# A change to a kernel

A Trainium2 kernel in Tile for eight cores. Each change is traced through the code before it is run; then its result is given, and at the end why.

## The inputs

From the reference program:

~~~python
D_MODEL = 1024
BATCH = 1
SEQ = 512
DEPTH = 1
D_MIX = D_MODEL
D_ATTN = D_MIX // 2
D_LRU = D_MIX - D_ATTN
HEAD_DIM = 64
N_ATTN_HEADS = D_ATTN // HEAD_DIM
N_LRU_BLOCKS = 8
LRU_BLOCK = D_LRU // N_LRU_BLOCKS
CONV_WIDTH = 4
LRU_C = 8.0
Q_BLOCK = 128
N_GROUPS = 4
EXPERTS_PER_GROUP = 4
N_EXPERTS = N_GROUPS * EXPERTS_PER_GROUP
TOP_K_IN_GROUP = 2
D_EXPERT = D_MODEL // 2
LN_EPS = 1e-5
RMS_EPS = 1e-6
NEG_INF = -1e30
DEEPNORM_ALPHA = (2.0 * DEPTH) ** 0.25
DEEPNORM_BETA = (8.0 * DEPTH) ** -0.25
D_IN = 3 * D_ATTN + N_ATTN_HEADS + 2 * D_LRU
kernel_name = "fox_rglru_hmoe_adaln_deepnorm_block"
_first_inputs = setup_float32
_narrow_inputs = setup_float32
~~~

The reference program's inputs, by name, type and shape, before any split over the cores:

~~~text
x: bfloat16 [1, 512, 1024]
c: bfloat16 [1, 1024]
w_ada: bfloat16 [1, 1024, 6144]
b_ada: bfloat16 [1, 6144]
w_in: bfloat16 [1, 1024, 2568]
b_f: bfloat16 [1, 8]
conv_w: bfloat16 [1, 4, 512]
conv_b: bfloat16 [1, 512]
w_rg: bfloat16 [1, 8, 64, 64]
b_rg: bfloat16 [1, 512]
w_ig: bfloat16 [1, 8, 64, 64]
b_ig: bfloat16 [1, 512]
lru_lambda: bfloat16 [1, 512]
g_attn: bfloat16 [1, 512]
g_lru: bfloat16 [1, 512]
w_out: bfloat16 [1, 1024, 1024]
ln1_g: bfloat16 [1, 1024]
ln1_b: bfloat16 [1, 1024]
w_grp: bfloat16 [1, 1024, 4]
b_grp: bfloat16 [1, 4]
w_exp: bfloat16 [1, 1024, 16]
b_exp: bfloat16 [1, 16]
w_e_gate: bfloat16 [1, 16, 1024, 512]
w_e_up: bfloat16 [1, 16, 1024, 512]
w_e_down: bfloat16 [1, 16, 512, 1024]
ln2_g: bfloat16 [1, 1024]
ln2_b: bfloat16 [1, 1024]
~~~

## The kernel

This version passes the check below. Parts that the changes do not touch are left out, as marked.

~~~python
import concourse.bass as bass
import concourse.tile as tile
from concourse import mybir
AF = mybir.ActivationFunctionType
OP = mybir.AluOpType
AX = mybir.AxisListType
F32 = mybir.dt.float32
BF = mybir.dt.bfloat16
ALPHA = 2.0 ** 0.25
EPS_Y = 1e-5 / 2.0 ** 0.5
C8 = ("core_a", "core_b", "hbm")
GROUPS = [list(range(8))]
def input_shard_spec():
    return {
        "c": (None, C8),
        "w_ada": (None, C8, None),
        "b_f": (None, C8),
        "conv_w": (None, None, C8),
        "conv_b": (None, C8),
        "w_rg": (None, C8, None, None),
        "b_rg": (None, C8),
        "w_ig": (None, C8, None, None),
# ... lines 23 to 30 left out
def kernel(tc, ins, outs):
# ... lines 32 to 34 left out
    V, S, G, T = nc.vector, nc.scalar, nc.gpsimd, nc.tensor
    E = mybir.EngineType
    NS = 7
# ... lines 38 to 42 left out
    ):
        cnt = [0]
        def t(shape, dt=F32, name=None, pool=sb, tag=None):
            cnt[0] += 1
            name = name or f"t{cnt[0]}"
            return pool.tile(shape, dt, name=name, tag=tag or name)
        def pf(name):
            return psp.tile([128, 512], F32, name=name, tag="ps")
        def pb(name):
            return psp.tile([128, 1024], BF, name=name, tag="ps")
        L = slice(64, 128)
        modr = t([128, 8, 16], F32, "modr")
        modr2 = t([32, 1024], BF, "modr2")
# ... lines 56 to 58 left out
        xTa = t([128, 8, NS * 128], BF, "xTa")
# ... lines 60 to 66 left out
        wada = t([128, 2048], BF, "wada")
# ... lines 68 to 75 left out
        row1 = t([1, 128], F32, "row1")
        V.memset(row1[:], 1.0)
        epsr = t([1, 2, 2], F32, "epsr")
# ... lines 79 to 84 left out
        S.activation(out=dum2[:], in_=dum[:], func=AF.Silu)
        identf = t([128, 128], F32, "identf")
        G.memset(identf[:], 1.0)
        G.affine_select(out=identf[:], in_=identf[:], pattern=[[-1, 128]], compare_op=OP.is_equal, fill=0.0, base=0, channel_multiplier=1)
        def small(name, shape, sl, src):
            tl = t(shape, BF, name)
            G.dma_start(out=tl[sl], in_=src)
            return tl
        def col64(name, key):
            return small(name, [128, 1], L, ins[key].rearrange("o (p k) -> p (o k)", k=1))
        lam = col64("lam", "lru_lambda")
# ... lines 96 to 102 left out
        ident = t([128, 128], BF, "ident")
        V.tensor_copy(out=ident[:], in_=identf[:])
        bada2 = t([128, 1024], BF, "bada2")
        V.memset(bada2[:], 0.0)
        J = t([128, 2, 64], F32, "J")
        V.tensor_scalar(out=J[:, 0], in0=identf[:, 0:64], scalar1=0.5, scalar2=None, op0=OP.mult)
        V.scalar_tensor_tensor(out=J[:, 0], in0=identf[:, 64:128], scalar=0.5, in1=J[:, 0], op0=OP.mult, op1=OP.add)
        V.tensor_copy(out=J[:, 1], in_=J[:, 0])
        JQ = t([128, 4, 32], F32, "JQ")
        f32_ = t([128, 32], F32, "f32_")
        V.tensor_reduce(out=f32_[:], in_=identf[:].rearrange("p (q c) -> p c q", c=32), axis=AX.X, op=OP.add)
        V.tensor_scalar(out=JQ[:], in0=f32_[:].unsqueeze(1).to_broadcast([128, 4, 32]), scalar1=0.25, scalar2=None, op0=OP.mult)
        f16 = t([128, 16], F32, "f16")
        V.tensor_reduce(out=f16[:], in_=identf[:].rearrange("p (r i) -> p i r", i=16), axis=AX.X, op=OP.add)
        E32 = t([128, 2, 16], BF, "E32")
        V.tensor_copy(out=E32[:], in_=f16[:].unsqueeze(1).to_broadcast([128, 2, 16]))
        ER = t([128, 8, 2, 16], BF, "ER")
# ... lines 120 to 122 left out
        V.tensor_reduce(out=f4[:], in_=identf[0:32, 0:32].rearrange("p (r v) -> p v r", v=4), axis=AX.X, op=OP.add)
        sel = t([32, 2, 128], BF, "sel")
# ... lines 125 to 132 left out
        on128 = t([128, 128], BF, "on128")
        V.memset(on128[:], 1.0)
        with tc.collective(replica_groups=GROUPS,
                           shared_outs=[modr[:], modr2[:], mixr[:], uc[:], cba[:], xTa[:], xres[:], ya[:], og[:]], sems=24) as cc:
            sem = cc.sems
            def exchange(k, dst, src, repeat=None, rearrange=None):
                return cc.remote_dma_broadcast_einops(dst, src, remote_sem=sem[k], repeat=repeat, rearrange=rearrange)
            def arrive(k, n, dst):
                cc.wait_inc(sem[k], n, acquire=[dst])
            scc = t([128, 1], BF, "scc")
# ... lines 143 to 161 left out
            for i in range(4):
                nc.sync.dma_start(out=wb[i][:], in_=ins["w_ada"][0, :, 2048 + i * 1024:3072 + i * 1024])
            nc.sync.dma_start(out=bada2[0:128:32, :], in_=ins["b_ada"][0, 2048:6144].rearrange("(i f) -> i f", i=4))
            wo = t([128, 8, 1024], BF, "wo")
            nc.sync.dma_start(out=wo[0:64], in_=ins["w_out"][0, 0:512].rearrange("(r p) n -> p r n", p=64))
            nc.sync.dma_start(out=wo[64:128], in_=ins["w_out"][0, 512:1024].rearrange("(r p) n -> p r n", p=64))
            xo = t([128, 512], BF, "xo")
            for h in range(2):
                for a in range(4):
                    p0 = h * 64 + a * 16
                    nc.sync.dma_start(out=xo[p0:p0 + 16, :],
                                      in_=ins["x"][0, bass.ds(pid * 16 + a * 128, 16), h * 512:(h + 1) * 512])
            def rowb(name, key, n, nq):
                w = 1024 // nq
                tl = t([nq * n, w], BF, name)
                for h in range(nq):
                    nc.sync.dma_start(out=tl[h * n:(h + 1) * n, :],
                                      in_=ins[key][0:1, h * w:(h + 1) * w].to_broadcast([n, w]))
                return tl
# ... lines 181 to 190 left out
            wd = t([128, 8, 1024], BF, "wd")
            def load_gu(g):
                for u, key in enumerate(("w_e_gate", "w_e_up")):
                    nc.sync.dma_start(out=wgu[:, g, u * 4:u * 4 + 4],
                                      in_=ins[key][0, g * 4:g * 4 + 4].rearrange("e (p r) n -> p e r n", r=8))
            load_gu(0)
            def warm(n):
                pw = pf("pw")
                for _ in range(n):
                    T.matmul(pw[:], lhsT=ident[:], rhs=wada[:, 0:512], start=True, stop=True)
            warm(9)
            xnT = t([128, 8, 512], BF, "xnT")
            st = t([128, 4, 2, 6], F32, "st")
            mv = t([128, 4, 2], F32, "mv")
            rs = t([128, 4], F32, "rs")
            def xstats(i):
                for h in range(2):
                    V.bn_stats(out=st[:, i, h, :], in_=xt[i][:, h * 512:(h + 1) * 512])
                V.bn_aggr(out=mv[:, i, :], in_=st[:, i])
                V.tensor_scalar(out=rs[:, i:i + 1], in0=mv[:, i, 1:2], scalar1=1e-5, scalar2=None, op0=OP.add)
                G.tensor_tensor(out=rs[:, i:i + 1], in0=rs[:, i:i + 1], in1=nhalf[:, 0:1], op=OP.pow)
            def xtr(i):
                xn = t([128, 1024], BF, f"xn{i}", tag=("tr", "ty")[i % 2])
                V.tensor_scalar(out=xn[:], in0=xt[i][:], scalar1=mv[:, i, 0:1], scalar2=rs[:, i:i + 1], op0=OP.subtract, op1=OP.mult)
                pT = pb("pT")
                for k in range(8):
                    T.transpose(pT[:, k * 128:(k + 1) * 128], xn[:, k * 128:(k + 1) * 128], ident[:])
                if i != 3:
                    warm(2)
                (V.tensor_copy if i == 3 else S.copy)(out=xnT[:, :, i * 128:(i + 1) * 128], in_=pT[:].rearrange("p (k n) -> p k n", k=8))
            def xstats_act(i):
                a1 = t([128, 4], F32, "a1")
                jk = t([128, 1024], BF, "jk", tag="gt_f")
                S.activation(out=jk[:], in_=xt[i][:], func=AF.Identity, accum_out=a1[:, 0:1])
                V.tensor_scalar(out=a1[:, 1:2], in0=a1[:, 0:1], scalar1=-1.0 / 1024, scalar2=None, op0=OP.mult)
                V.tensor_scalar(out=mv[:, i, 0:1], in0=a1[:, 0:1], scalar1=1.0 / 1024, scalar2=None, op0=OP.mult)
                S.activation(out=jk[:], in_=xt[i][:], func=AF.Square, bias=a1[:, 1:2], accum_out=a1[:, 2:3])
                return a1
# ... lines 229 to 257 left out
            UO = UOx[:, 1:513]
# ... lines 259 to 280 left out
            for hh in range(2):
# ... lines 282 to 285 left out
                V.scalar_tensor_tensor(out=bada2[:, hh * 512:(hh + 1) * 512], in0=bada2[:, hh * 512:(hh + 1) * 512], scalar=0.125,
                                       in1=psR[:], op0=OP.mult, op1=OP.add)
            n1 = exchange(1, modr2[:], bada2[0:128:32, :], repeat="R i f -> S (R i) f")
            G.memset(wd[:, 0, 0:2], 0.0)
            nc.sync.dma_start(out=wd[:], in_=ins["w_e_down"][0].rearrange("(q e) k n -> (e k) q n", e=2))
            load_gu(1)
            arrive(1, n1, modr2[:])
            psB = pf("psB")
            for k in range(8):
                T.matmul(psB[:, 64:129], lhsT=shb[:, k:k + 1].to_broadcast([128, 128]), rhs=win[:, k, 256:321], start=(k == 0), stop=(k == 7))
# ... lines 296 to 338 left out
            V.tensor_scalar(out=kT[:], in0=p2[0:64, :], scalar1=bq[0:64, 1:2], scalar2=None, op0=OP.add)
            S.activation(out=gl[L], in_=p2[L, :], func=AF.Gelu_apprx_tanh, bias=bq[L, 1:2])
            S.activation(out=ti[L], in_=pi[L, :], func=AF.Tanh, scale=0.5, bias=hb[L, 1:2])
            S.activation(out=aa[L], in_=tr[L], func=AF.Exp, scale=spc[L, 1:2], bias=spc[L, 1:2])
            iot = t([128, NS * 128], mybir.dt.float16, "iot")
            G.iota(iot[:], pattern=[[1, NS * 128]], base=0, channel_multiplier=0, allow_small_or_imprecise_dtypes=True)
            T4 = t([128, 4], F32, "T4")
            G.iota(T4[:], pattern=[[128, 4]], base=0, channel_multiplier=0, allow_small_or_imprecise_dtypes=True)
# ... lines 347 to 355 left out
            V.memset(nb[:], 0.0)
            def rowall(v, name, evict, tag):
                r_ = t([128, 1024], BF, name, tag=tag)
                for h in range(2):
                    p = pf("pm")
                    T.matmul(p[:], lhsT=sel[:, v, :], rhs=modr2[:, h * 512:(h + 1) * 512], start=True, stop=True)
                    if evict is V:
                        V.tensor_scalar(out=r_[:, h * 512:(h + 1) * 512], in0=p[:], scalar1=1.0, scalar2=1.0 / ALPHA, op0=OP.add, op1=OP.mult)
                    else:
                        S.activation(out=r_[:, h * 512:(h + 1) * 512], in_=p[:], func=AF.Copy, scale=1.0 / ALPHA, bias=1.0 / ALPHA)
                return r_
            def rowown(v, name, add, tag):
                p = pf("pm")
                for h in range(2):
                    T.matmul(p[:], lhsT=selh[:, v, h, :], rhs=modr2[:, h * 512:(h + 1) * 512], start=(h == 0), stop=(h == 1))
                r_ = t([128, 512], F32, name, tag=tag)
                S.activation(out=r_[:], in_=p[:], func=AF.Copy, bias=add)
                return r_
            nms, pls = [], []
            def att_qk(i):
                n = (i + 1) * 128
                pl = pf("pl")
                T.matmul(pl[:, 0:n], lhsT=qT[:, i * 128:n], rhs=kT[:, 0:n], start=True, stop=False, skip_group_check=True)
                T.matmul(pl[:, i * 128:n], lhsT=ident[:], rhs=mask[:], start=False, stop=False, skip_group_check=True)
                for j in range(i + 1):
                    for z in range(2):
                        T.matmul(pl[:, j * 128:n], lhsT=spb[:, z, j:j + 1].to_broadcast([128, 128]), rhs=UO[:, 0:n - j * 128],
                                 start=False, stop=(j == i and z == 1), skip_group_check=True)
                pls.append(pl)
            def att_max(i):
                n = (i + 1) * 128
                nm = t([128, 4], F32, f"nm{i}")
                V.tensor_reduce(out=nm[:, 0:1], in_=pls[i][:, 0:n], axis=AX.X, op=OP.max)
                V.tensor_scalar(out=nm[:, 1:2], in0=nm[:, 0:1], scalar1=-1.0, scalar2=None, op0=OP.mult)
                nms.append(nm)
            pes = t([128, 4, 512], BF, "pes", tag="wp")
            def att_exp(i):
                n = (i + 1) * 128
                S.activation(out=pes[:, i, 0:n], in_=pls[i][:, 0:n], func=AF.Exp, bias=nms[i][:, 1:2], accum_out=nms[i][:, 2:3])
            pTs = t([128, 4, 512], BF, "pTs", tag="wada")
            po = []
            mix = t([128, 4, 66], F32, "mix")
            mixb = mix[:].bitcast(BF)
            def att_tr(i):
                n = (i + 1) * 128
                pt = pb("pt")
                for j in range(i + 1):
                    T.transpose(pt[:, j * 128:(j + 1) * 128], pes[:, i, j * 128:(j + 1) * 128], ident[:])
                V.tensor_copy(out=pTs[:, 0:i + 1, i * 128:n], in_=pt[:, 0:n].rearrange("p (j q) -> p j q", q=128))
                V.reciprocal(out=nms[i][:, 3:4], in_=nms[i][:, 2:3])
            def att_pv(i):
                n = (i + 1) * 128
                for j in range(i + 1):
                    T.matmul(po[0][:, i * 64:(i + 1) * 64], lhsT=pTs[:, j, i * 128:n], rhs=vb[:, j, :], start=(j == 0), stop=(j == i))
                junk = t([128, 64], BF, "junk", pool=wk)
                S.activation(out=junk[:], in_=po[0][:, i * 64:(i + 1) * 64], func=AF.Square, scale=nms[i][:, 3:4], accum_out=mix[:, i, 64:65])
                V.scalar_tensor_tensor(out=mixb[:, i, 0:64], in0=po[0][:, i * 64:(i + 1) * 64], scalar=nms[i][:, 3:4], in1=gB[:, 0:64], op0=OP.mult, op1=OP.mult)
            for i in range(4):
                att_qk(i)
            att_max(0)
            att_max(1)
            a2 = t([128, 512], F32, "a2", tag="tr")
            V.tensor_mul(out=a2[L], in0=aa[L], in1=aa[L])
            V.scalar_tensor_tensor(out=a2[L], in0=a2[L], scalar=1.0, in1=ty[L], op0=OP.add, op1=OP.mult)
            att_exp(0)
            att_exp(1)
            att_max(2)
            att_exp(2)
            att_max(3)
            att_exp(3)
            V.scalar_tensor_tensor(out=ti[L], in0=ti[L], scalar=1.0, in1=xcb[L], op0=OP.add, op1=OP.mult)
            sq = t([128, 512], F32, "sq", tag="ty")
            S.activation(out=sq[L], in_=a2[L], func=AF.Sqrt, scale=0.25)
            po.append(pf("po"))
            att_tr(0)
            att_tr(1)
            gt1 = rowall(0, "gt1", V, "x0")
            for r in range(5):
                G.tensor_tensor(out=wo[:, r, :], in0=wo[:, r, :], in1=gt1[:], op=OP.mult)
            V.tensor_mul(out=ti[L], in0=ti[L], in1=sq[L])
            V.tensor_tensor_scan(out=hs[L], data0=aa[L], data1=ti[L], initial=0.0, op0=OP.mult, op1=OP.add)
            att_pv(0)
            att_pv(1)
            att_tr(2)
            lo = t([128, 512], BF, "lo", tag="xcb")
            V.tensor_mul(out=lo[L], in0=hs[L], in1=gl[L])
            plo = pb("plo")
            att_tr(3)
            att_pv(2)
            for a in range(4):
                T.transpose(plo[:, a * 64:(a + 1) * 64], lo[L, a * 128:(a + 1) * 128], ident[L, 64:128])
            plv = plo[:, 0:256].rearrange("p (a n) -> p a n", a=4)
            V.tensor_tensor(out=mixb[:, :, 64:128], in0=plv, in1=gB[:, 64:128].unsqueeze(1).to_broadcast([128, 4, 64]), op=OP.mult)
            for a in range(4):
                junk = t([128, 64], BF, "junk", pool=wk)
                S.activation(out=junk[:], in_=plv[:, a], func=AF.Square, accum_out=mix[:, a, 65:66])
            att_pv(3)
            n2 = exchange(2, mixr[:], mix[:].rearrange("p a n -> p (a n)"), rearrange="R (S i) f -> S (R i) f")
            G.memset(wgu[:, 2, 0, 0, 0:2], 0.0)
            load_gu(2)
            load_gu(3)
            l2g, l2b = rowb("l2g", "ln2_g", 32, 4), rowb("l2b", "ln2_b", 32, 4)
            arrive(2, n2, mixr[:])
            shf = rowown(0, "shf", 0.0, "x1")
            sc1f = rowown(1, "sc1f", 1.0, "x2")
            gtf = rowall(1, "gtf", V, "x3")
            py = pf("py")
            T.matmul(py[:], lhsT=ident[:], rhs=xo[:], start=True, stop=False, skip_group_check=True)
            for r in range(5, 8):
                V.tensor_tensor(out=wo[:, r, :], in0=wo[:, r, :], in1=gt1[:], op=OP.mult)
            G.tensor_copy(out=wr[:, :, 0:4], in_=wrg_[:])
            G.tensor_copy(out=wr[:, :, 4:20], in_=wre_[:])
# ... lines 468 to 471 left out
            D = t([128, 2, 4, 16], F32, "D")
# ... lines 473 to 490 left out
            for r in range(8):
                for h in range(2):
                    T.matmul(py[64 * h:64 * h + 64, :], lhsT=mixs[:, r].rearrange("p a i -> p (a i)"), rhs=wo[:, r, h * 512:(h + 1) * 512],
                             start=False, stop=(r == 7), skip_group_check=True)
            def norm_a(src):
                s6 = t([128, 6], F32, "s6", pool=wk)
                V.bn_stats(out=s6[:], in_=src)
                m2 = t([128, 3], F32, "m2", pool=wk)
                V.bn_aggr(out=m2[:, 0:2], in_=s6[:])
                return m2
            def norm_pairs(src, e_, gain, bias, o, view=None):
                m2 = norm_a(src)
                pj = pf("pj")
# ... lines 504 to 534 left out
            lgt = t([64, 20], F32, "lgt")
            V.tensor_add(out=lgt[:], in0=prt[0:64, 0:20], in1=br[:])
            sm = t([64, 8], F32, "sm")
            V.tensor_reduce(out=sm[:, 0:1], in_=lgt[:, 0:4], axis=AX.X, op=OP.max)
            V.tensor_scalar(out=sm[:, 1:2], in0=sm[:, 0:1], scalar1=-1.0, scalar2=None, op0=OP.mult)
            eg = t([64, 4], F32, "eg")
            S.activation(out=eg[:], in_=lgt[:, 0:4], func=AF.Exp, bias=sm[:, 1:2], accum_out=sm[:, 2:3])
            eq = t([64, 4], F32, "eq")
            V.tensor_scalar(out=eq[:], in0=lgt[:, 0:4], scalar1=sm[:, 0:1], scalar2=None, op0=OP.is_ge)
            run = t([64, 5], F32, "run")
            V.memset(run[:], 0.0)
            V.tensor_tensor_scan(out=run[:, 1:5], data0=eq[:], data1=eq[:], initial=0.0, op0=OP.max, op1=OP.max)
            rt = t([64, 8], BF, "rt")
            oh = t([64, 4], F32, "oh")
            V.tensor_sub(out=oh[:], in0=run[:, 1:5], in1=run[:, 0:4])
            V.tensor_copy(out=rt[:, 4:8], in_=oh[:])
            le = t([64, 4, 4], F32, "le")
            V.tensor_tensor(out=le[:], in0=lgt[:, 4:20].rearrange("p (g e) -> p e g", g=4),
                            in1=oh[:].unsqueeze(1).to_broadcast([64, 4, 4]), op=OP.mult)
            l8 = t([64, 8], F32, "l8")
            V.memset(l8[:], -1e30)
            V.tensor_reduce(out=l8[:, 0:4], in_=le[:], axis=AX.X, op=OP.add)
            top = t([64, 8], F32, "top")
            V.max(out=top[:], in_=l8[:])
            V.tensor_scalar(out=sm[:, 3:4], in0=top[:, 0:1], scalar1=-1.0, scalar2=None, op0=OP.mult)
            ex = t([64, 4], F32, "ex")
            S.activation(out=ex[:], in_=l8[:, 0:4], func=AF.Exp, bias=sm[:, 3:4])
            S.activation(out=sm[:, 4:5], in_=top[:, 1:2], func=AF.Exp, bias=sm[:, 3:4])
            S.activation(out=dum2[:], in_=dum[:], func=AF.Silu)
            V.tensor_scalar(out=sm[:, 4:5], in0=sm[:, 4:5], scalar1=1.0, scalar2=sm[:, 2:3], op0=OP.add, op1=OP.mult)
            V.reciprocal(out=sm[:, 5:6], in_=sm[:, 4:5])
            mk = t([64, 4], F32, "mk")
            V.tensor_scalar(out=mk[:], in0=l8[:, 0:4], scalar1=top[:, 1:2], scalar2=sm[:, 5:6], op0=OP.is_ge, op1=OP.mult)
            V.tensor_mul(out=rt[:, 0:4], in0=ex[:], in1=mk[:])
            n4 = 0
            for a in range(4):
                n4 += exchange(4, cba[:, a, :], rt[a * 16:(a + 1) * 16, :], repeat="R i e -> S (R i) e")
# ... lines 572 to 590 left out
            pos = t([128, 4], F32, "pos")
            V.tensor_reduce(out=pos[:], in_=pq[:], axis=AX.X, op=OP.add)
            P = t([128, 4, NS * 128], BF, "P", tag="xnT")
            for c0, c1 in ((0, 256), (256, NS * 128)):
                for a in range(4):
                    V.tensor_scalar(out=P[:, a, c0:c1], in0=iot[:, c0:c1], scalar1=pos[:, a:a + 1], scalar2=None, op0=OP.is_equal)
            gf = t([128, NS, 4], F32, "gf")
            V.tensor_tensor(out=gf[:], in0=se[:, 1:5].unsqueeze(1).to_broadcast([128, NS, 4]), in1=J7[:], op=OP.is_le)
# ... lines 599 to 601 left out
            V.tensor_scalar(out=gi[:, 0:NS], in0=gs[:], scalar1=3.0, scalar2=None, op0=OP.min)
            V.tensor_copy(out=meta[:, :, 0:4], in_=cba[:, :, 0:4])
            xg = t([128, NS * 128], BF, "xg", tag="x1")
            for k, (c0, c1) in enumerate(((0, 256), (256, 512), (512, NS * 128))):
                pX = pf("pX")
                for a in range(4):
                    T.matmul(pX[:, 0:c1 - c0], lhsT=uc[:, a, 0].rearrange("p h f -> p (h f)"), rhs=P[:, a, c0:c1], start=(a == 0), stop=(a == 3))
                if k == 0:
                    S.copy(out=xg[:, 0:128], in_=pX[:, 0:128])
                    nx0 = exchange(5, xTa[:, :, 0:128], xg[:, 0:128], repeat="R p n -> S p R n")
                    S.copy(out=xg[:, 128:256], in_=pX[:, 128:256])
                    nx1 = exchange(6, xTa[:, :, 128:256], xg[:, 128:256], repeat="R p n -> S p R n")
                else:
                    S.copy(out=xg[:, c0:c1], in_=pX[:, 0:c1 - c0])
                    n = exchange(6 + k, xTa[:, :, c0:c1], xg[:, c0:c1], repeat="R p n -> S p R n")
                    if k == 1:
                        nx2 = n
                    else:
                        nx3 = n
            pm7 = pf("pm7")
            for j in range(NS):
                for a in range(4):
# ... lines 624 to 627 left out
            V.scalar_tensor_tensor(out=ix[:], in0=csl[:, :, 6], scalar=-4096.0, in1=csl[:, :, 4], op0=OP.mult, op1=OP.add)
            idx = t([128, 8], mybir.dt.uint32, "idx")
            V.scalar_tensor_tensor(out=idx[:, 0:NS], in0=ix[:], scalar=4096.0, in1=csl[:, :, 5], op0=OP.add, op1=OP.add)
            arrive(5, nx0, xTa[:, :, 0:128])
            arrive(6, nx1, xTa[:, :, 128:256])
            arrive(7, nx2, xTa[:, :, 256:512])
            arrive(8, nx3, xTa[:, :, 512:NS * 128])
            regs = {}
            hs_, pzs, m2s = {}, {}, {}
            def m_gu(j):
                g = T.value_load(gi[0:1, j:j + 1], min_val=0, max_val=3)
                regs[j] = g
                pg = pf("pg")
                for r in range(8):
                    T.matmul(pg[:], lhsT=xTa[:, r, j * 128:(j + 1) * 128], rhs=wgu[:, bass.ds(g, 1), :, r, :].rearrange("p g u n -> p (g u) n"),
                             start=(r == 0), stop=(r == 7))
                sg = t([128, 256], BF, "sg", pool=wk)
                S.activation(out=sg[:], in_=pg[:, 0:256], func=AF.Silu)
                s2 = t([128, 256], BF, "s2", pool=wk)
                V.tensor_tensor(out=s2[:].rearrange("p (e n) -> p e n", e=4), in0=sg[:].rearrange("p (e n) -> p e n", e=4),
                                in1=csl[:, j, 0:4].unsqueeze(2).to_broadcast([128, 4, 64]), op=OP.mult)
                hh = t([128, 256], BF, "hh", pool=wk)
                V.tensor_mul(out=hh[:], in0=s2[:], in1=pg[:, 256:512])
                hs_[j] = hh
            hTs = {}
            def m_t(j):
                p = pb("pht")
                for q in range(2):
                    T.transpose(p[:, q * 128:(q + 1) * 128], hs_[j][:, q * 128:(q + 1) * 128], ident[:])
                hT = t([128, 2, 128], BF, "hT", pool=wk)
                S.copy(out=hT[:].rearrange("p q n -> p (q n)"), in_=p[:, 0:256])
                hTs[j] = hT
            def m_d(j):
                hT = hTs[j]
                yp = t([128, 1024], BF, f"yp{j}", tag=("win", "wp")[j % 2])
                wdv = wd[:].rearrange("p (g q) n -> p g q n", q=2)
                for h in range(2):
                    pd = pf("pd")
                    for q in range(2):
                        T.matmul(pd[:], lhsT=hT[:, q, :], rhs=wdv[:, bass.ds(regs[j], 1), q, h * 512:(h + 1) * 512].rearrange("p g n -> p (g n)"),
                                 start=(q == 0), stop=(q == 1))
                    S.copy(out=yp[:, h * 512:(h + 1) * 512], in_=pd[:])
                n = exchange(10 + j, ya[:, j, :], yp[:], rearrange="R (S i) f -> S (R i) f")
                arrive(10 + j, n, ya[:, j, :])
            def m_f1(j):
                pz = pf("pz")
                for q in range(4):
                    T.matmul(pz[32 * q:32 * q + 32, 0:256], lhsT=E32[:].rearrange("p a i -> p (a i)"), rhs=ya[:, j, q * 256:(q + 1) * 256],
                             start=True, stop=False, tile_position=(0, 32 * q), skip_group_check=True)
                for r4 in range(4):
                    for q in range(4):
                        h, r = q // 2, (q % 2) * 4 + r4
                        T.matmul(pz[32 * q:32 * q + 32, r4 * 64:(r4 + 1) * 64], lhsT=ER[:, r].rearrange("p a i -> p (a i)"),
                                 rhs=xres[:, j * 128 + h * 64:j * 128 + (h + 1) * 64],
                                 start=False, stop=(r4 == 3), tile_position=(0, 32 * q), skip_group_check=True)
                pzs[j] = pz
                m2 = norm_a(pz[:, 0:256])
                V.scalar_tensor_tensor(out=m2[:, 1:2], in0=m2[:, 0:1], scalar=m2[:, 0:1], in1=m2[:, 1:2], op0=OP.mult, op1=OP.add)
                m2s[j] = m2
            def m_f2(j):
                src, m2 = pzs[j][:, 0:256], m2s[j]
                pj = pf("pj")
                T.matmul(pj[:, 0:2], lhsT=row1[:], rhs=epsr[:, 0, :], start=True, stop=False, skip_group_check=True)
                T.matmul(pj[:, 0:2], lhsT=JQ[:].rearrange("p a b -> p (a b)"), rhs=m2[:, 0:2], start=False, stop=True, skip_group_check=True)
                q = t([128, 4], F32, "q4", pool=wk)
                V.tensor_copy(out=q[:, 0:1], in_=pj[:, 0:1])
                V.tensor_mul(out=q[:, 1:2], in0=q[:, 0:1], in1=q[:, 0:1])
                V.tensor_sub(out=q[:, 1:2], in0=pj[:, 1:2], in1=q[:, 1:2])
                G.tensor_tensor(out=q[:, 2:3], in0=q[:, 1:2], in1=nhalf[:, 0:1], op=OP.pow)
                tm = t([128, 256], F32, "tmz", pool=wk)
                V.scalar_tensor_tensor(out=tm[:], in0=src, scalar=q[:, 0:1], in1=l2g[:], op0=OP.subtract, op1=OP.mult)
                zb = t([128, 256], BF, "zb", pool=wk)
                V.scalar_tensor_tensor(out=zb[:], in0=tm[:], scalar=q[:, 2:3], in1=l2b[:], op0=OP.mult, op1=OP.add)
                n = 0
                for z in range(4):
                    n += exchange(17 + j, og[:, j, z * 256:(z + 1) * 256], zb[32 * z:32 * z + 16, :], repeat="R i f -> S (R i) f")
                arrive(17 + j, n, og[:, j, :])
            def m_out(j):
                G.indirect_dma_start(out=out[0], out_offset=bass.IndirectOffsetOnAxis(ap=idx[:, j:j + 1], axis=0),
                                     in_=og[:, j, :], in_offset=None, bounds_check=511, oob_is_err=False)
            m_gu(0)
            m_gu(1)
            m_t(0)
            xs = t([128, NS * 128], BF, "xs", tag="x2")
            for j0, j1 in ((0, 4), (4, NS)):
                pR = pf("pR")
# ... lines 714 to 717 left out
                V.tensor_copy(out=xs[:, j0 * 128:j1 * 128], in_=pR[:, 0:(j1 - j0) * 128])
            nr = exchange(9, xres[:], xs[:], rearrange="R (S i) f -> S (R i) f")
            arrive(9, nr, xres[:])
            m_d(0)
            for j in range(2, NS):
                m_gu(j)
                if j >= 4:
                    m_f2(j - 4)
                m_t(j - 1)
                if j >= 3:
                    m_f1(j - 3)
                m_d(j - 1)
                if j >= 5:
                    m_out(j - 5)
            m_t(NS - 1)
            m_f1(NS - 3)
            m_d(NS - 1)
            m_f2(NS - 4)
            m_out(NS - 5)
            m_f2(NS - 3)
            m_f1(NS - 2)
            m_f2(NS - 2)
            m_out(NS - 4)
            m_f1(NS - 1)
            m_f2(NS - 1)
            for j in range(NS - 3, NS):
                m_out(j)
~~~

## The check

Each version is built for the chip and then run in the instruction-level simulator with its race detector on. The run must end, and the outputs must be finite and agree with the reference within bounds. A version can fail by a data race, a semaphore race, a deadlock, NaN or inf, wrong values, a read of memory that it has not written, or a refusal by the build. The simulator fills memory that was never written with NaN and refuses most reads of bytes that still belong to an earlier tile. Tile gives a tile its slot at its first write; tiles of one tag take their slots in the order in which the code first writes them, while other ready work may be reordered; a deadlock over slots is found when the kernel is built.

## Change 1, to the kernel above

~~~diff
--- before.py
+++ after.py
@@ -162,9 +162,6 @@
             for i in range(4):
                 nc.sync.dma_start(out=wb[i][:], in_=ins["w_ada"][0, :, 2048 + i * 1024:3072 + i * 1024])
             nc.sync.dma_start(out=bada2[0:128:32, :], in_=ins["b_ada"][0, 2048:6144].rearrange("(i f) -> i f", i=4))
-            wo = t([128, 8, 1024], BF, "wo")
-            nc.sync.dma_start(out=wo[0:64], in_=ins["w_out"][0, 0:512].rearrange("(r p) n -> p r n", p=64))
-            nc.sync.dma_start(out=wo[64:128], in_=ins["w_out"][0, 512:1024].rearrange("(r p) n -> p r n", p=64))
             xo = t([128, 512], BF, "xo")
             for h in range(2):
                 for a in range(4):
@@ -193,11 +190,10 @@
                 for u, key in enumerate(("w_e_gate", "w_e_up")):
                     nc.sync.dma_start(out=wgu[:, g, u * 4:u * 4 + 4],
                                       in_=ins[key][0, g * 4:g * 4 + 4].rearrange("e (p r) n -> p e r n", r=8))
-            load_gu(0)
-            def warm(n):
+            def warm(n, src=None):
                 pw = pf("pw")
                 for _ in range(n):
-                    T.matmul(pw[:], lhsT=ident[:], rhs=wada[:, 0:512], start=True, stop=True)
+                    T.matmul(pw[:], lhsT=ident[:], rhs=src or wada[:, 0:512], start=True, stop=True)
             warm(9)
             xnT = t([128, 8, 512], BF, "xnT")
             st = t([128, 4, 2, 6], F32, "st")
@@ -286,9 +282,12 @@
                 V.scalar_tensor_tensor(out=bada2[:, hh * 512:(hh + 1) * 512], in0=bada2[:, hh * 512:(hh + 1) * 512], scalar=0.125,
                                        in1=psR[:], op0=OP.mult, op1=OP.add)
             n1 = exchange(1, modr2[:], bada2[0:128:32, :], repeat="R i f -> S (R i) f")
-            G.memset(wd[:, 0, 0:2], 0.0)
+            wo = t([128, 8, 1024], BF, "wo")
+            G.memset(wo[:, 0, 0:2], 0.0)
+            nc.sync.dma_start(out=wo[0:64], in_=ins["w_out"][0, 0:512].rearrange("(r p) n -> p r n", p=64))
+            nc.sync.dma_start(out=wo[64:128], in_=ins["w_out"][0, 512:1024].rearrange("(r p) n -> p r n", p=64))
+            load_gu(0)
             nc.sync.dma_start(out=wd[:], in_=ins["w_e_down"][0].rearrange("(q e) k n -> (e k) q n", e=2))
-            load_gu(1)
             arrive(1, n1, modr2[:])
             psB = pf("psB")
             for k in range(8):
@@ -339,6 +338,13 @@
             V.tensor_scalar(out=kT[:], in0=p2[0:64, :], scalar1=bq[0:64, 1:2], scalar2=None, op0=OP.add)
             S.activation(out=gl[L], in_=p2[L, :], func=AF.Gelu_apprx_tanh, bias=bq[L, 1:2])
             S.activation(out=ti[L], in_=pi[L, :], func=AF.Tanh, scale=0.5, bias=hb[L, 1:2])
+            pc = pf("pc")
+            for i in range(4):
+                for z in range(2):
+                    T.matmul(pc[:, i * 128:512], lhsT=spb[:, z, i:i + 1].to_broadcast([128, 128]), rhs=UO[:, 0:512 - i * 128],
+                             start=(i + z == 0), stop=(i == 3 and z == 1), skip_group_check=True)
+            cum = t([128, 512], F32, "cum")
+            V.tensor_copy(out=cum[:], in_=pc[:])
             S.activation(out=aa[L], in_=tr[L], func=AF.Exp, scale=spc[L, 1:2], bias=spc[L, 1:2])
             iot = t([128, NS * 128], mybir.dt.float16, "iot")
             G.iota(iot[:], pattern=[[1, NS * 128]], base=0, channel_multiplier=0, allow_small_or_imprecise_dtypes=True)
@@ -371,29 +377,32 @@
                 r_ = t([128, 512], F32, name, tag=tag)
                 S.activation(out=r_[:], in_=p[:], func=AF.Copy, bias=add)
                 return r_
-            nms, pls = [], []
+            gt1 = t([128, 1024], BF, "gt1")
+            pgt1 = []
+            for h in range(2):
+                p = pf("pm")
+                T.matmul(p[:], lhsT=sel[:, 0, :], rhs=modr2[:, h * 512:(h + 1) * 512], start=True, stop=True)
+                pgt1.append(p)
+            nms, pls, lgs = [], [], []
             def att_qk(i):
                 n = (i + 1) * 128
                 pl = pf("pl")
                 T.matmul(pl[:, 0:n], lhsT=qT[:, i * 128:n], rhs=kT[:, 0:n], start=True, stop=False, skip_group_check=True)
-                T.matmul(pl[:, i * 128:n], lhsT=ident[:], rhs=mask[:], start=False, stop=False, skip_group_check=True)
-                for j in range(i + 1):
-                    for z in range(2):
-                        T.matmul(pl[:, j * 128:n], lhsT=spb[:, z, j:j + 1].to_broadcast([128, 128]), rhs=UO[:, 0:n - j * 128],
-                                 start=False, stop=(j == i and z == 1), skip_group_check=True)
+                T.matmul(pl[:, i * 128:n], lhsT=ident[:], rhs=mask[:], start=False, stop=True, skip_group_check=True)
                 pls.append(pl)
             def att_max(i):
                 n = (i + 1) * 128
                 nm = t([128, 4], F32, f"nm{i}")
-                V.tensor_reduce(out=nm[:, 0:1], in_=pls[i][:, 0:n], axis=AX.X, op=OP.max)
-                V.tensor_scalar(out=nm[:, 1:2], in0=nm[:, 0:1], scalar1=-1.0, scalar2=None, op0=OP.mult)
+                lg = t([128, 512], F32, f"lg{i}", tag=f"x{i}")
+                V.tensor_tensor_reduce(out=lg[:, 0:n], in0=pls[i][:, 0:n], in1=cum[:, 0:n], scale=-1.0, scalar=1e38,
+                                       op0=OP.add, op1=OP.min, accum_out=nm[:, 1:2])
+                lgs.append(lg)
                 nms.append(nm)
             pes = t([128, 4, 512], BF, "pes", tag="wp")
             def att_exp(i):
                 n = (i + 1) * 128
-                S.activation(out=pes[:, i, 0:n], in_=pls[i][:, 0:n], func=AF.Exp, bias=nms[i][:, 1:2], accum_out=nms[i][:, 2:3])
+                S.activation(out=pes[:, i, 0:n], in_=lgs[i][:, 0:n], func=AF.Exp, scale=-1.0, bias=nms[i][:, 1:2], accum_out=nms[i][:, 2:3])
             pTs = t([128, 4, 512], BF, "pTs", tag="wada")
-            po = []
             mix = t([128, 4, 66], F32, "mix")
             mixb = mix[:].bitcast(BF)
             def att_tr(i):
@@ -406,61 +415,65 @@
             def att_pv(i):
                 n = (i + 1) * 128
                 for j in range(i + 1):
-                    T.matmul(po[0][:, i * 64:(i + 1) * 64], lhsT=pTs[:, j, i * 128:n], rhs=vb[:, j, :], start=(j == 0), stop=(j == i))
+                    T.matmul(po[:, i * 64:(i + 1) * 64], lhsT=pTs[:, j, i * 128:n], rhs=vb[:, j, :], start=(j == 0), stop=(j == i))
+                V.scalar_tensor_tensor(out=mixb[:, i, 0:64], in0=po[:, i * 64:(i + 1) * 64], scalar=nms[i][:, 3:4], in1=gB[:, 0:64], op0=OP.mult, op1=OP.mult)
                 junk = t([128, 64], BF, "junk", pool=wk)
-                S.activation(out=junk[:], in_=po[0][:, i * 64:(i + 1) * 64], func=AF.Square, scale=nms[i][:, 3:4], accum_out=mix[:, i, 64:65])
-                V.scalar_tensor_tensor(out=mixb[:, i, 0:64], in0=po[0][:, i * 64:(i + 1) * 64], scalar=nms[i][:, 3:4], in1=gB[:, 0:64], op0=OP.mult, op1=OP.mult)
+                S.activation(out=junk[:], in_=po[:, i * 64:(i + 1) * 64], func=AF.Square, scale=nms[i][:, 3:4], accum_out=mix[:, i, 64:65])
             for i in range(4):
                 att_qk(i)
             att_max(0)
             att_max(1)
+            for h in range(2):
+                V.tensor_scalar(out=gt1[:, h * 512:(h + 1) * 512], in0=pgt1[h][:], scalar1=1.0, scalar2=1.0 / ALPHA, op0=OP.add, op1=OP.mult)
+            for r in range(5):
+                G.tensor_tensor(out=wo[:, r, :], in0=wo[:, r, :], in1=gt1[:], op=OP.mult)
             a2 = t([128, 512], F32, "a2", tag="tr")
+            att_max(2)
             V.tensor_mul(out=a2[L], in0=aa[L], in1=aa[L])
             V.scalar_tensor_tensor(out=a2[L], in0=a2[L], scalar=1.0, in1=ty[L], op0=OP.add, op1=OP.mult)
-            att_exp(0)
-            att_exp(1)
-            att_max(2)
-            att_exp(2)
             att_max(3)
-            att_exp(3)
-            V.scalar_tensor_tensor(out=ti[L], in0=ti[L], scalar=1.0, in1=xcb[L], op0=OP.add, op1=OP.mult)
+            for i in range(4):
+                att_exp(i)
             sq = t([128, 512], F32, "sq", tag="ty")
             S.activation(out=sq[L], in_=a2[L], func=AF.Sqrt, scale=0.25)
-            po.append(pf("po"))
+            V.scalar_tensor_tensor(out=ti[L], in0=ti[L], scalar=1.0, in1=xcb[L], op0=OP.add, op1=OP.mult)
+            po = pf("po")
             att_tr(0)
             att_tr(1)
-            gt1 = rowall(0, "gt1", V, "x0")
-            for r in range(5):
-                G.tensor_tensor(out=wo[:, r, :], in0=wo[:, r, :], in1=gt1[:], op=OP.mult)
+            att_pv(0)
+            att_tr(2)
             V.tensor_mul(out=ti[L], in0=ti[L], in1=sq[L])
             V.tensor_tensor_scan(out=hs[L], data0=aa[L], data1=ti[L], initial=0.0, op0=OP.mult, op1=OP.add)
-            att_pv(0)
+            att_tr(3)
             att_pv(1)
-            att_tr(2)
+            att_pv(2)
             lo = t([128, 512], BF, "lo", tag="xcb")
             V.tensor_mul(out=lo[L], in0=hs[L], in1=gl[L])
+            lo2 = t([128, 512], BF, "lo2", tag="kT")
+            S.activation(out=lo2[L], in_=lo[L], func=AF.Square)
+            att_pv(3)
             plo = pb("plo")
-            att_tr(3)
-            att_pv(2)
             for a in range(4):
                 T.transpose(plo[:, a * 64:(a + 1) * 64], lo[L, a * 128:(a + 1) * 128], ident[L, 64:128])
             plv = plo[:, 0:256].rearrange("p (a n) -> p a n", a=4)
             V.tensor_tensor(out=mixb[:, :, 64:128], in0=plv, in1=gB[:, 64:128].unsqueeze(1).to_broadcast([128, 4, 64]), op=OP.mult)
+            pss = pf("pss")
             for a in range(4):
-                junk = t([128, 64], BF, "junk", pool=wk)
-                S.activation(out=junk[:], in_=plv[:, a], func=AF.Square, accum_out=mix[:, a, 65:66])
-            att_pv(3)
+                T.matmul(pss[:, a:a + 1], lhsT=lo2[L, a * 128:(a + 1) * 128], rhs=on128[L, 0:1], start=True, stop=True)
+            V.tensor_copy(out=mix[:, :, 65:66], in_=pss[:, 0:4].unsqueeze(2))
             n2 = exchange(2, mixr[:], mix[:].rearrange("p a n -> p (a n)"), rearrange="R (S i) f -> S (R i) f")
-            G.memset(wgu[:, 2, 0, 0, 0:2], 0.0)
+            G.memset(wgu[:, 1, 0, 0, 0:2], 0.0)
+            load_gu(1)
             load_gu(2)
             load_gu(3)
             l2g, l2b = rowb("l2g", "ln2_g", 32, 4), rowb("l2b", "ln2_b", 32, 4)
             arrive(2, n2, mixr[:])
             shf = rowown(0, "shf", 0.0, "x1")
             sc1f = rowown(1, "sc1f", 1.0, "x2")
-            gtf = rowall(1, "gtf", V, "x3")
+            gtf = rowall(1, "gtf", S, "x3")
             py = pf("py")
             T.matmul(py[:], lhsT=ident[:], rhs=xo[:], start=True, stop=False, skip_group_check=True)
+            warm(4, UO)
             for r in range(5, 8):
                 V.tensor_tensor(out=wo[:, r, :], in0=wo[:, r, :], in1=gt1[:], op=OP.mult)
             G.tensor_copy(out=wr[:, :, 0:4], in_=wrg_[:])
@@ -535,37 +548,36 @@
             lgt = t([64, 20], F32, "lgt")
             V.tensor_add(out=lgt[:], in0=prt[0:64, 0:20], in1=br[:])
             sm = t([64, 8], F32, "sm")
+            run = t([64, 5], F32, "run")
+            V.memset(run[:], 0.0)
+            l8 = t([64, 16], F32, "l8")
+            V.memset(l8[:], -1e30)
             V.tensor_reduce(out=sm[:, 0:1], in_=lgt[:, 0:4], axis=AX.X, op=OP.max)
-            V.tensor_scalar(out=sm[:, 1:2], in0=sm[:, 0:1], scalar1=-1.0, scalar2=None, op0=OP.mult)
-            eg = t([64, 4], F32, "eg")
-            S.activation(out=eg[:], in_=lgt[:, 0:4], func=AF.Exp, bias=sm[:, 1:2], accum_out=sm[:, 2:3])
             eq = t([64, 4], F32, "eq")
             V.tensor_scalar(out=eq[:], in0=lgt[:, 0:4], scalar1=sm[:, 0:1], scalar2=None, op0=OP.is_ge)
-            run = t([64, 5], F32, "run")
-            V.memset(run[:], 0.0)
             V.tensor_tensor_scan(out=run[:, 1:5], data0=eq[:], data1=eq[:], initial=0.0, op0=OP.max, op1=OP.max)
             rt = t([64, 8], BF, "rt")
             oh = t([64, 4], F32, "oh")
             V.tensor_sub(out=oh[:], in0=run[:, 1:5], in1=run[:, 0:4])
-            V.tensor_copy(out=rt[:, 4:8], in_=oh[:])
+            V.tensor_scalar(out=sm[:, 1:2], in0=sm[:, 0:1], scalar1=-1.0, scalar2=None, op0=OP.mult)
+            eg = t([64, 4], F32, "eg")
+            S.activation(out=eg[:], in_=lgt[:, 0:4], func=AF.Exp, bias=sm[:, 1:2], accum_out=sm[:, 2:3])
             le = t([64, 4, 4], F32, "le")
             V.tensor_tensor(out=le[:], in0=lgt[:, 4:20].rearrange("p (g e) -> p e g", g=4),
                             in1=oh[:].unsqueeze(1).to_broadcast([64, 4, 4]), op=OP.mult)
-            l8 = t([64, 8], F32, "l8")
-            V.memset(l8[:], -1e30)
+            V.tensor_copy(out=rt[:, 4:8], in_=oh[:])
             V.tensor_reduce(out=l8[:, 0:4], in_=le[:], axis=AX.X, op=OP.add)
-            top = t([64, 8], F32, "top")
-            V.max(out=top[:], in_=l8[:])
-            V.tensor_scalar(out=sm[:, 3:4], in0=top[:, 0:1], scalar1=-1.0, scalar2=None, op0=OP.mult)
-            ex = t([64, 4], F32, "ex")
-            S.activation(out=ex[:], in_=l8[:, 0:4], func=AF.Exp, bias=sm[:, 3:4])
-            S.activation(out=sm[:, 4:5], in_=top[:, 1:2], func=AF.Exp, bias=sm[:, 3:4])
+            V.max(out=l8[:, 8:16], in_=l8[:, 0:8])
+            dl = t([64, 16], F32, "dl")
+            V.tensor_scalar(out=dl[:, 0:10], in0=l8[:, 0:10], scalar1=l8[:, 8:9], scalar2=None, op0=OP.subtract)
+            ex = t([64, 16], F32, "ex")
+            S.activation(out=ex[:, 0:10], in_=dl[:, 0:10], func=AF.Exp)
             S.activation(out=dum2[:], in_=dum[:], func=AF.Silu)
-            V.tensor_scalar(out=sm[:, 4:5], in0=sm[:, 4:5], scalar1=1.0, scalar2=sm[:, 2:3], op0=OP.add, op1=OP.mult)
+            V.tensor_scalar(out=sm[:, 4:5], in0=ex[:, 9:10], scalar1=1.0, scalar2=sm[:, 2:3], op0=OP.add, op1=OP.mult)
             V.reciprocal(out=sm[:, 5:6], in_=sm[:, 4:5])
             mk = t([64, 4], F32, "mk")
-            V.tensor_scalar(out=mk[:], in0=l8[:, 0:4], scalar1=top[:, 1:2], scalar2=sm[:, 5:6], op0=OP.is_ge, op1=OP.mult)
-            V.tensor_mul(out=rt[:, 0:4], in0=ex[:], in1=mk[:])
+            V.tensor_scalar(out=mk[:], in0=l8[:, 0:4], scalar1=l8[:, 9:10], scalar2=sm[:, 5:6], op0=OP.is_ge, op1=OP.mult)
+            V.tensor_mul(out=rt[:, 0:4], in0=ex[:, 0:4], in1=mk[:])
             n4 = 0
             for a in range(4):
                 n4 += exchange(4, cba[:, a, :], rt[a * 16:(a + 1) * 16, :], repeat="R i e -> S (R i) e")
@@ -591,7 +603,7 @@
             pos = t([128, 4], F32, "pos")
             V.tensor_reduce(out=pos[:], in_=pq[:], axis=AX.X, op=OP.add)
             P = t([128, 4, NS * 128], BF, "P", tag="xnT")
-            for c0, c1 in ((0, 256), (256, NS * 128)):
+            for c0, c1 in ((0, 128), (128, 512), (512, NS * 128)):
                 for a in range(4):
                     V.tensor_scalar(out=P[:, a, c0:c1], in0=iot[:, c0:c1], scalar1=pos[:, a:a + 1], scalar2=None, op0=OP.is_equal)
             gf = t([128, NS, 4], F32, "gf")
@@ -602,22 +614,13 @@
             V.tensor_scalar(out=gi[:, 0:NS], in0=gs[:], scalar1=3.0, scalar2=None, op0=OP.min)
             V.tensor_copy(out=meta[:, :, 0:4], in_=cba[:, :, 0:4])
             xg = t([128, NS * 128], BF, "xg", tag="x1")
-            for k, (c0, c1) in enumerate(((0, 256), (256, 512), (512, NS * 128))):
+            nx = []
+            for k, (c0, c1) in enumerate(((0, 128), (128, 256), (256, 512), (512, NS * 128))):
                 pX = pf("pX")
                 for a in range(4):
                     T.matmul(pX[:, 0:c1 - c0], lhsT=uc[:, a, 0].rearrange("p h f -> p (h f)"), rhs=P[:, a, c0:c1], start=(a == 0), stop=(a == 3))
-                if k == 0:
-                    S.copy(out=xg[:, 0:128], in_=pX[:, 0:128])
-                    nx0 = exchange(5, xTa[:, :, 0:128], xg[:, 0:128], repeat="R p n -> S p R n")
-                    S.copy(out=xg[:, 128:256], in_=pX[:, 128:256])
-                    nx1 = exchange(6, xTa[:, :, 128:256], xg[:, 128:256], repeat="R p n -> S p R n")
-                else:
-                    S.copy(out=xg[:, c0:c1], in_=pX[:, 0:c1 - c0])
-                    n = exchange(6 + k, xTa[:, :, c0:c1], xg[:, c0:c1], repeat="R p n -> S p R n")
-                    if k == 1:
-                        nx2 = n
-                    else:
-                        nx3 = n
+                S.copy(out=xg[:, c0:c1], in_=pX[:, 0:c1 - c0])
+                nx.append(exchange(5 + k, xTa[:, :, c0:c1], xg[:, c0:c1], repeat="R p n -> S p R n"))
             pm7 = pf("pm7")
             for j in range(NS):
                 for a in range(4):
@@ -628,12 +631,13 @@
             V.scalar_tensor_tensor(out=ix[:], in0=csl[:, :, 6], scalar=-4096.0, in1=csl[:, :, 4], op0=OP.mult, op1=OP.add)
             idx = t([128, 8], mybir.dt.uint32, "idx")
             V.scalar_tensor_tensor(out=idx[:, 0:NS], in0=ix[:], scalar=4096.0, in1=csl[:, :, 5], op0=OP.add, op1=OP.add)
-            arrive(5, nx0, xTa[:, :, 0:128])
-            arrive(6, nx1, xTa[:, :, 128:256])
-            arrive(7, nx2, xTa[:, :, 256:512])
-            arrive(8, nx3, xTa[:, :, 512:NS * 128])
+            arrive(5, nx[0], xTa[:, :, 0:128])
+            arrive(6, nx[1], xTa[:, :, 128:256])
+            arrive(7, nx[2], xTa[:, :, 256:512])
+            arrive(8, nx[3], xTa[:, :, 512:NS * 128])
             regs = {}
             hs_, pzs, m2s = {}, {}, {}
+            pgs = {}
             def m_gu(j):
                 g = T.value_load(gi[0:1, j:j + 1], min_val=0, max_val=3)
                 regs[j] = g
@@ -643,6 +647,9 @@
                              start=(r == 0), stop=(r == 7))
                 sg = t([128, 256], BF, "sg", pool=wk)
                 S.activation(out=sg[:], in_=pg[:, 0:256], func=AF.Silu)
+                pgs[j] = pg, sg
+            def m_h(j):
+                pg, sg = pgs[j]
                 s2 = t([128, 256], BF, "s2", pool=wk)
                 V.tensor_tensor(out=s2[:].rearrange("p (e n) -> p e n", e=4), in0=sg[:].rearrange("p (e n) -> p e n", e=4),
                                 in1=csl[:, j, 0:4].unsqueeze(2).to_broadcast([128, 4, 64]), op=OP.mult)
@@ -666,7 +673,7 @@
                     for q in range(2):
                         T.matmul(pd[:], lhsT=hT[:, q, :], rhs=wdv[:, bass.ds(regs[j], 1), q, h * 512:(h + 1) * 512].rearrange("p g n -> p (g n)"),
                                  start=(q == 0), stop=(q == 1))
-                    S.copy(out=yp[:, h * 512:(h + 1) * 512], in_=pd[:])
+                    (V.tensor_copy if j == NS - 1 and h == 0 else S.copy)(out=yp[:, h * 512:(h + 1) * 512], in_=pd[:])
                 n = exchange(10 + j, ya[:, j, :], yp[:], rearrange="R (S i) f -> S (R i) f")
                 arrive(10 + j, n, ya[:, j, :])
             def m_f1(j):
@@ -684,16 +691,19 @@
                 m2 = norm_a(pz[:, 0:256])
                 V.scalar_tensor_tensor(out=m2[:, 1:2], in0=m2[:, 0:1], scalar=m2[:, 0:1], in1=m2[:, 1:2], op0=OP.mult, op1=OP.add)
                 m2s[j] = m2
-            def m_f2(j):
-                src, m2 = pzs[j][:, 0:256], m2s[j]
+            qs = {}
+            def m_f2a(j):
+                m2 = m2s[j]
                 pj = pf("pj")
-                T.matmul(pj[:, 0:2], lhsT=row1[:], rhs=epsr[:, 0, :], start=True, stop=False, skip_group_check=True)
-                T.matmul(pj[:, 0:2], lhsT=JQ[:].rearrange("p a b -> p (a b)"), rhs=m2[:, 0:2], start=False, stop=True, skip_group_check=True)
+                T.matmul(pj[:, 0:2], lhsT=JQ[:].rearrange("p a b -> p (a b)"), rhs=m2[:, 0:2], start=True, stop=True)
                 q = t([128, 4], F32, "q4", pool=wk)
-                V.tensor_copy(out=q[:, 0:1], in_=pj[:, 0:1])
-                V.tensor_mul(out=q[:, 1:2], in0=q[:, 0:1], in1=q[:, 0:1])
-                V.tensor_sub(out=q[:, 1:2], in0=pj[:, 1:2], in1=q[:, 1:2])
+                V.tensor_copy(out=q[:, 0:2], in_=pj[:, 0:2])
+                V.tensor_mul(out=q[:, 3:4], in0=q[:, 0:1], in1=q[:, 0:1])
+                V.scalar_tensor_tensor(out=q[:, 1:2], in0=q[:, 1:2], scalar=EPS_Y, in1=q[:, 3:4], op0=OP.add, op1=OP.subtract)
                 G.tensor_tensor(out=q[:, 2:3], in0=q[:, 1:2], in1=nhalf[:, 0:1], op=OP.pow)
+                qs[j] = q
+            def m_f2b(j):
+                src, q = pzs[j][:, 0:256], qs[j]
                 tm = t([128, 256], F32, "tmz", pool=wk)
                 V.scalar_tensor_tensor(out=tm[:], in0=src, scalar=q[:, 0:1], in1=l2g[:], op0=OP.subtract, op1=OP.mult)
                 zb = t([128, 256], BF, "zb", pool=wk)
@@ -706,8 +716,7 @@
                 G.indirect_dma_start(out=out[0], out_offset=bass.IndirectOffsetOnAxis(ap=idx[:, j:j + 1], axis=0),
                                      in_=og[:, j, :], in_offset=None, bounds_check=511, oob_is_err=False)
             m_gu(0)
-            m_gu(1)
-            m_t(0)
+            m_h(0)
             xs = t([128, NS * 128], BF, "xs", tag="x2")
             for j0, j1 in ((0, 4), (4, NS)):
                 pR = pf("pR")
@@ -718,27 +727,29 @@
                 V.tensor_copy(out=xs[:, j0 * 128:j1 * 128], in_=pR[:, 0:(j1 - j0) * 128])
             nr = exchange(9, xres[:], xs[:], rearrange="R (S i) f -> S (R i) f")
             arrive(9, nr, xres[:])
-            m_d(0)
-            for j in range(2, NS):
+            for j in range(1, NS):
+                m_t(j - 1)
                 m_gu(j)
+                if j >= 3:
+                    m_f2a(j - 3)
+                m_h(j)
+                if j >= 3:
+                    m_f2b(j - 3)
+                m_d(j - 1)
+                if j >= 2:
+                    m_f1(j - 2)
                 if j >= 4:
-                    m_f2(j - 4)
-                m_t(j - 1)
-                if j >= 3:
-                    m_f1(j - 3)
-                m_d(j - 1)
-                if j >= 5:
-                    m_out(j - 5)
+                    m_out(j - 4)
             m_t(NS - 1)
-            m_f1(NS - 3)
+            m_f2a(NS - 3)
             m_d(NS - 1)
-            m_f2(NS - 4)
-            m_out(NS - 5)
-            m_f2(NS - 3)
+            m_f2b(NS - 3)
             m_f1(NS - 2)
-            m_f2(NS - 2)
+            m_f2a(NS - 2)
+            m_f2b(NS - 2)
             m_out(NS - 4)
             m_f1(NS - 1)
-            m_f2(NS - 1)
+            m_f2a(NS - 1)
+            m_f2b(NS - 1)
             for j in range(NS - 3, NS):
                 m_out(j)
~~~

### Trace

1. The hunks in order.
 - `wo` and its two DMAs move to after `exchange(1)`, gated by `G.memset(wo[:, 0, 0:2], 0.0)`. `load_gu(0)` moves there as well, and the `wd` memset goes.
 - `warm` gains `src`.
 - `pc` (tag `ps`) and `cum` (F32, 2 KiB) are new.
 - `gt1` gets its own tag and two early PSUM tiles `pm`.
 - `att_qk` loses its decay matmuls. `att_max` becomes a `tensor_tensor_reduce` into `lg{i}` on tags `x0` to `x3`, and `att_exp` reads `lg`.
 - `po` becomes a plain tile and the attention steps are reordered.
 - `lo2` (tag `kT`) and `pss` replace four Square activations.
 - `load_gu(1)` moves after `exchange(2)`. `gtf` is evicted on ScalarE, and `warm(4, UO)` is added.
 - The router uses `l8` [64,16], `dl` and `ex` [64,16].
 - The chunks of `P` and `xg` change, on semaphores 5 to 8.
 - `m_gu` splits off `m_h`, `m_f2` splits in two, the `epsr` matmul goes, and the loop is rescheduled.

2. Weights. Is `wo` read before it is filled? The first printed readers are `G.tensor_tensor(out=wo[:, r, :], ...)` after `att_max(1)`, later in code than both DMAs. The DMAs fill partitions 0-63 and 64-127, and the memset lies under the first, so Tile orders that overlap. `wd` is now first written by its own DMA, which covers it whole. `wgu` group 0 is loaded after `exchange(1)`, groups 1 to 3 after `exchange(2)`. All four precede `m_gu`, whose dynamic index depends on the whole tile. No read precedes its write.

3. `warm`. The default operand `wada` is later replaced by `pTs` on tag `wada`; does the late call touch it? `warm(4, UO)` passes `UO`, so `src or ...` takes `UO`, provided an access pattern is truthy as an ordinary object. `UO = UOx[:, 1:513]` has 512 columns, matching `pw`. `pw` has its own bank, so its `start=True` does not clear bits under `py`.

4. `pc`. Trips: i=0 writes columns 0:512 with `start` on z=0 only; i=1 writes 128:512 from `UO[:, 0:384]`; i=3 writes 384:512 from `UO[:, 0:128]`. The first matmul covers the full bank, so every later one adds. The old loop for row block i added block j over `j*128:n` from `UO[:, 0:n - j*128]`. At column c both read `UO[:, c - j*128]`, and blocks j>i lie beyond n. Hence `cum[:, 0:n]` equals the removed sum. The writer of `spb` is in the left-out lines, so its place before `pc` is not visible. `UO` is named before it.

5. Softmax. `lg = -(pl + cum)`, and the accumulator takes the minimum starting from 1e38, giving -max in `nm[:, 1:2]`. `att_exp` computes exp(-1·lg + nm1) = exp(logit - max). A masked entry is a large positive `lg` that becomes exp of a large negative number, so zero; the minimum ignores it. In0 is the only PSUM input, which the Trainium skill's PSUM page requires of VectorE (a second PSUM tensor would read as zeros). `cum` is in SBUF. Columns 2 and 3 of `nm` keep their writers, the exp and the reciprocal. The removed max in column 0 has no printed reader left.

6. Tags. Each `lg` takes 512·4 = 2048 bytes; `shf` on `x1` and `sc1f` on `x2` already have that size. Does `lg1` block `shf`? `att_exp(1)` is its last reader and comes before `shf`. `lg3` ends at `att_exp(3)`, before `gtf`. The printed earlier readers of `xt[i]` are the statistics and transposes, done long before. `gt1` no longer needs `x0`. `lo2` follows `kT`, whose last printed reader is `att_qk(3)`; no attention read of `kT` comes later. Any left-out user of these tags cannot be checked.

7. PSUM slots under tag `ps`. First writes run `pc, pm, pm, pl0..pl3, po, pt...`. `pc` is freed by the `cum` copy, which needs nothing later. `pl0` and `pl1` are freed by `att_max`, the two `pm` tiles by the `gt1` writes after `att_max(1)`. Before any of these must be freed, `pm`×2 plus `pl`×4 is six, and `po` is seven. The pool depth is left out; eight banks exist. At `pt` for i=0, the frees of `pc`, `pm` and `pl` depend only on matmuls already issued, so with eight slots no cycle closes.

8. `att_pv` now closes over `po`, assigned before the first call. Order: tr0, tr1, pv0, tr2, tr3, pv1, pv2, pv3; each pv follows its tr. In the bank, each group finishes before the next starts, on disjoint 64-column ranges. A later `start` clears bits but not data, as the PSUM page says, so finished columns survive.

9. `lo2` and `pss`. `lo2[L]` is written on partitions 64-127 only, and the matmul reads only `L` of it and of `on128`, which was memset whole. Output `pss[:, a:a+1]` is [128,1], summing 64 squares: the old accumulator value, with bf16 rounding of each square averaged over 64 terms. Four starts in one bank clear bits, not data. The copy to `mix[:, :, 65:66]` is [128,4,1] on both sides. `mixb` covers F32 columns 0:64, `att_pv` writes 64, so all 66 columns are written before `exchange(2)`.

10. `a2`, `sq`, `ti`. `ti` is replaced by `(ti+1)*xcb` before `ti*sq`, as before; `lo` on tag `xcb` follows the last read of `xcb`. `gtf` on ScalarE yields p/ALPHA + 1/ALPHA, the same expression.

11. Router. `l8` is filled with -1e30, 0:4 replaced, then the maxima of 0:8 go to 8:16, disjoint ranges. `dl[:, 0:10]` reads ten written columns; column 8 is 0, column 9 is second minus top. `ex[:, 9:10]` therefore equals the old `sm[:, 4:5]`. Exp of about -1e30 is 0, finite. `mk` uses `l8[:, 9:10]`, formerly `top[:, 1:2]`. `sm[:, 2:3]` is still written by the group exp before use.

12. Chunks. `P` is written over 0:128, 128:512, 512:896, a full cover. Semaphores 5+k for k=0..3 carry 128, 128, 256 and 384 columns, and the `arrive` lines name those same ranges with `nx[0]` to `nx[3]`. One exchange uses each semaphore, so no wait can be met by another's increments.

13. Loop. j=1: t0, gu1, h1, d0. j=2: t1, gu2, h2, d1, f1(0). j=3: t2, gu3, f2a(0), h3, f2b(0), d2, f1(1). j=6: t5, gu6, f2a(3), h6, f2b(3), d5, f1(4), out(2). Tail: t6, f2a4, d6, f2b4, f1(5), f2a5, f2b5, out3, f1(6), f2a6, f2b6, out 4 to 6. Each index appears once per stage and after its producer. `sg`, `hh`, `hT`, `m2` and `q4` are each consumed before their next writer, so even one slot in `wk` would do. At most one `pz` awaits a reader when the next is made.

14. `m_f2a`: `pj` is one matmul with start and stop; q0 is the mean, q1 the second moment, q3 the squared mean. `(q1 + EPS_Y) - q3` gives the variance plus epsilon. The filling of `epsr` is left out, but an epsilon of this order cannot move the result visibly. The last `m_d` splits its halves of `yp` between VectorE and ScalarE; the exchange depends on both.

15. Weighing. No printed line gives a fault. The riskiest new access is `lg{i}` on tags `x0` to `x3`, closed by `att_exp(i)` standing before `shf`, `sc1f` and `gtf`; the arithmetic is closed by `scale=-1.0` in both instructions. Left-out lines (tags, `spb`, pool depth, SBUF total) keep some doubt. The forecast is a pass.

Verdict before the run: it passes the check (chance of passing: 83 in 100).

### Result

The version passed the check.

## Why change 1 passed

A near version deadlocked:

~~~text
concourse.bass_interp.DeadlockException: Deadlock detected!
Tile pTs_577 (needed by I-623, InstTensorCopy from kernel.py::413) is waiting for a slot of tag 'wada' of pool 'sb' (bufs=1); all of that tag's slots are held by wada_125.
If the tiles on a line above must be live at the same time, raise bufs= for their tag or give some of them another tag.
Core 0, ins I-624, InstReciprocal from kernel.py::414 deadlocked waiting for instruction I-623, InstTensorCopy from kernel.py::413 to start in instruction I-624
Core 0, ins I-628, InstTensorCopy from kernel.py::413 deadlocked waiting for instruction I-624, InstReciprocal from kernel.py::414 to start in instruction I-628
[cut]
~~~

From that version to this one:

~~~diff
--- before.py
+++ after.py
@@ -191,8 +191,8 @@
                     nc.sync.dma_start(out=wgu[:, g, u * 4:u * 4 + 4],
                                       in_=ins[key][0, g * 4:g * 4 + 4].rearrange("e (p r) n -> p e r n", r=8))
-            def warm(n):
+            def warm(n, src=None):
                 pw = pf("pw")
                 for _ in range(n):
-                    T.matmul(pw[:], lhsT=ident[:], rhs=wada[:, 0:512], start=True, stop=True)
+                    T.matmul(pw[:], lhsT=ident[:], rhs=src or wada[:, 0:512], start=True, stop=True)
             warm(9)
             xnT = t([128, 8, 512], BF, "xnT")
@@ -474,5 +474,5 @@
             py = pf("py")
             T.matmul(py[:], lhsT=ident[:], rhs=xo[:], start=True, stop=False, skip_group_check=True)
-            warm(4)
+            warm(4, UO)
             for r in range(5, 8):
                 V.tensor_tensor(out=wo[:, r, :], in0=wo[:, r, :], in1=gt1[:], op=OP.mult)
~~~

Change 1 adds a late warm-up after `arrive(2, n2, mixr[:])`, and that is where it could most easily have broken. `pTs = t([128, 4, 512], BF, "pTs", tag="wada")` needs the slot of `wada` at its first write, the `V.tensor_copy` into `pTs` in `att_tr(0)`.

The near version called `warm(4)`, which read `wada[:, 0:512]` after all of attention in the code. Its message says that `pTs_577`, needed by I-623, waits for a slot of tag `wada` (`bufs=1`), all held by `wada_125`. The copy needed `wada` released. The release needed the late matmuls, and those stand on TensorE behind the `att_pv` matmuls that read `pTs`. They cannot be moved ahead of them all: `pw` shares the tag `ps` with `po`, whose first write is in `att_pv(0)`, and tiles of one tag are first written in code order. The part of the message printed here does not name the late reader. The two versions differ only in the operand of that call and in the parameter of `warm` that carries it, which pins it.

Here `warm(4, UO)` makes `rhs=src or wada[:, 0:512]` pick `UO`, so this call leaves `wada` alone and the slot can pass to `pTs`. In the kernel before the change the only printed `warm` calls are `warm(9)` and the `warm(2)` in `xtr`, both written before attention; the calls of `xtr` are in left-out lines.

The deciding rule is in the section on the check and in the message: a tile takes its slot at its first write, and one slot serves the tag. That matmuls run in program order is stated by the Trainium skill's TensorE page.

The trace in hindsight. The forecast was right. Step 3 decided it: it asked whether the late call touches `wada`, now under `pTs`, and closed that with `UO`. It did not spell out the cycle that a read of `wada` there would make, and step 15 ranked `lg{i}` as the riskiest access instead. Step 7 is false in its order: a tile takes its slot at its first write, and `po` is first written in `att_pv(0)`, so the order is `pc`, `pm`, `pm`, `pl0` to `pl3`, two `pt`, then `po`, and the seventh tile after `pc` is a `pt`, not `po`. Step 2 is inexact: the memset of `wo[:, 0, 0:2]` spans all 128 partitions and so lies under both DMAs, not only the first. Neither slip changes the forecast. Steps 4 (`spb`), 6 (other users of the tags), 7 (pool depth) and 14 (filling of `epsr`) rested partly on left-out lines. The result settles for this check that no slot cycle, unwritten read or value error arose from them, and that `src or ...` accepts an access pattern. It settles nothing about the chip.

To carry over. When a change adds a late call of a helper that reads a fixed tile, check whether a tile with the same single-slot tag is first written before that call; a late read of the old tile, queued behind users of the new one, closes a cycle.
